# A change to a kernel

A Trainium2 kernel in raw Bass. Each change is traced through the code before it is run; then its result is given, and at the end why.

## The inputs

From the reference program:

~~~python
D_MODEL = 1024
BATCH = 1
SEQ = 256
DEPTH = 2
N_MIXERS = 2
N_SSD_LAYERS = (DEPTH + N_MIXERS - 1) // N_MIXERS
N_MLA_LAYERS = DEPTH // N_MIXERS
N_SUBLAYERS = 3
D_FF = 2816
FFN_RES_WEIGHT = 0.5
NORM_EPS = 1e-6
SSD_EXPAND = 2
D_INNER = SSD_EXPAND * D_MODEL
SSD_HEAD_DIM = 64
SSD_HEADS = D_INNER // SSD_HEAD_DIM
SSD_GROUPS = 8
SSD_HEADS_PER_GROUP = SSD_HEADS // SSD_GROUPS
SSD_STATE = 128
SSD_CONV = 5
SSD_CHUNK = 128
SSD_CONV_CH = D_INNER + 2 * SSD_GROUPS * SSD_STATE
SSD_IN = D_INNER + SSD_CONV_CH + 2 * SSD_HEADS
SSD_NORM_GROUP = D_INNER // SSD_GROUPS
MLA_HEADS = 16
MLA_Q_LORA = 384
MLA_KV_LORA = 256
MLA_NOPE = 64
MLA_ROPE = 32
MLA_V = 64
MLA_QK = MLA_NOPE + MLA_ROPE
MLA_IN = MLA_Q_LORA + MLA_KV_LORA + MLA_ROPE
ROPE_THETA = 10000.0
ATTN_Q_BLOCK = 128
MAX_POS_OFFSET = 1024
MIX_WIDTH = D_MODEL
RWKV_WIDTH = MIX_WIDTH // 2
HEAD_SIZE = 64
RWKV_HEADS = RWKV_WIDTH // HEAD_SIZE
DECAY_LORA = 64
AAA_LORA = 64
MV_LORA = 32
GATE_LORA = 128
def setup_inputs(seed=0):
    out = dict(first_inputs(seed))
    for name, value in second_inputs(seed + 1).items():
        if name != "x":
            out[name + "_2"] = value
    return out
def setup_inputs(seed=0):
    import zlib
    import numpy as np
    out = dict(_drawn_inputs(seed))
    spreads = {}
    factors = {'ssd_conv_b': 4.225,
     'ssd_d': 7.223,
     'mla_q_norm_g': 8.0,
     'mla_kv_norm_g': 4.238,
     'mla_q_head_g': 8.0,
     'mla_k_head_g': 8.0,
     'ada_b_2': 5.023,
     'ln1_g_2': 8.0,
     'w_up_2': 64.0,
     'a0_2': 6.565,
     'a_up_2': 7.354,
     'vres_down_2': 8.0,
     'vres_mu_2': 8.0,
     'vres_v0_2': 34.729,
     'vres_up_2': 8.0,
     'k_k_2': 64.0,
     'k_a_2': 8.0,
     'r_k_2': 7.165,
     'lnx_g_2': 64.0,
     'lnx_b_2': 64.0,
     'pool_scale_2': 64.0,
     'ln2_g_2': 64.0,
     'lnf_g_2': 31.035,
     'w0_2': 8.0,
     'peer_q_2': 4.028,
     'peer_keys_2': 4.54,
     'peer_u_2': 4.454,
     'peer_v_2': 3.638}
    for name, (base, spread) in spreads.items():
        noise = np.random.default_rng([zlib.crc32(name.encode()), seed]).standard_normal(out[name].shape)
        drawn = base * np.exp(spread * noise) if base else spread * noise
        out[name] = jnp.asarray(drawn.astype(out[name].dtype))
    for name, factor in factors.items():
        out[name] = (out[name] * factor).astype(out[name].dtype)
    return out
~~~

## The kernel

This version passes the check below. Parts that the changes do not touch are left out, as marked.

~~~python
from contextlib import ExitStack
import numpy as np
import concourse.bass as bass
from concourse import mybir
F32 = mybir.dt.float32
BF16 = mybir.dt.bfloat16
I32 = mybir.dt.int32
U32 = mybir.dt.uint32
ALU = mybir.AluOpType
ACT = mybir.ActivationFunctionType
AX = mybir.AxisListType
P = 128
D = 1024
T = 256
DT = D // P
TT = T // P
FF = 2816
FT = FF // P
# ... lines 19 to 22 left out
MH, NOPE, ROPE, QK, MV = 16, 64, 32, 96, 64
# ... lines 24 to 26 left out
CH = 16
NCH = T // CH
GN_EPS = 64e-5
# ... lines 30 to 35 stand in the diff
    def add(name, count):
# ... lines 37 to 59 stand in the diff
BASE, NBLOCKS = stream_plan()
COLS = {}
def _cols():
    n = 0
    for name, k in [
        ("c", 8), ("c_2", 8), ("norm_g", 48), ("b_mod", 144), ("ada_b", 96), ("ln1", 16), ("ln2", 16), ("lnf", 8),
# ... lines 66 to 73 left out
NCOLS = _cols()
CONSTS = {}
def _consts():
    n = 0
    for name, k in [("ident", P), ("ones", P), ("iota", P), ("half", P), ("mask4", 4 * P), ("maskn", 2 * P),
                    ("restart", T), ("recip", 4 * T), ("rope", QK), ("causal", 2 * P)]:
        CONSTS[name] = (n, k)
        n += k
    return n
# ... lines 83 to 89 stand in the diff
    "ssd_exp", "ssd_m", "ssd_y", "ssd_yev", "ssd_yz", "ssd_ysq", "ssd_ysum", "ssd_ysqrt", "ssd_yn",
    "mla_w", "mla_latsq", "mla_latsum", "mla_latsqrt", "mla_lat", "mla_proj", "mla_pev", "mla_kpe", "mla_sq",
    "mla_sum", "mla_sqrt", "mla_qkn", "mla_rot", "mla_rope", "mla_angr", "mla_ang", "mla_logit", "mla_max", "mla_exp",
    "mla_prob", "mla_pt", "mla_pts", "mla_o", "mla_oev",
    "rw_w", "rw_shift", "rw_lo", "rw_lora", "rw_gates", "rw_vres", "rw_vresa", "rw_kksq", "rw_kksum", "rw_kksqrt",
    "rw_ld", "rw_exps", "rw_feat", "rw_zeroed", "rw_tr", "rw_trev", "rw_mat", "rw_matev", "rw_neu", "rw_neuev",
    "rw_x", "rw_xev", "rw_pq", "rw_pqev", "rw_gh", "rw_ghev", "rw_zy", "rw_zyev", "rw_step", "rw_state",
    "rw_y", "rw_yall", "rw_mean", "rw_cent", "rw_zpad", "rw_var", "rw_sd", "rw_bonus", "rw_bon", "rw_mix", "rw_pool", "rw_pl",
# ... lines 98 to 109 stand in the diff
        h = sb("h", [P, DT, T])
        vfirst = sb("vfirst", [P, 4, T])
        cols = sb("cols", [P, NCOLS])
        kept = sb("kept", [P, KEPT])
        ident, ones, iota, half = (kept[:, i * P:(i + 1) * P] for i in range(4))
# ... lines 115 to 121 stand in the diff
        PS = ctx.enter_context(nc.psum_tensor("psum", [P, 8, 512], F32))
        acc = PS[:, 4:8, :].rearrange("p b (s t) -> p (b s) t", s=2)
        sil = work[:, 0:1024].rearrange("p (b t) -> p b t", b=4)
        gat = work[:, 1024:2048].rearrange("p (b t) -> p b t", b=4)
        SQ = AR[:, 120:128, :]
        ATF = AR[:, 0:FT, :]
        def col(name, k=0, n=1):
            return cols[:, COLS[name] + k:COLS[name] + k + n]
        def const(name):
            s, n = CONSTS[name]
            return consts_d[:, s:s + n]
# ... lines 133 to 138 left out
        EV, n_ev = {}, 0
        for name, count in (("ssd_z", ZT), ("ssd_xbc", XBCT), ("ssd_dt", 1), ("mla_in", 6), (("mix_in", 0), 18),
                            (("peer_q", 0), 16), (("mix_in", 1), 19), (("peer_q", 1), 16)):
# ... lines 142 to 147 stand in the diff
        DTF, AF, SF, AUX = (AR[0:64, 80 + i, :] for i in range(4))
        NST = AR[:, 84, 0:128].rearrange("p (a b) -> p a b", a=TT)
        DTT = AR[:, 84, 128:256].rearrange("p (a b) -> p a b", a=TT)
# ... lines 151 to 158 left out
        IDB = ctx.enter_context(nc.sbuf_tensor("ident_bf16", [P, P], BF16))
# ... lines 160 to 171 left out
        STAT = AR[:, 30, :]
# ... lines 173 to 219 left out
        block = ctx.enter_context(nc.Block())
        @block.sync
        def _(sp):
            sp.dma_start(cols[:, :], cols_d).then_inc(sem["loads"], 16)
            sp.dma_start(x[:, :, :], x_d).then_inc(sem["loads"], 16)
            sp.dma_start(kept[:, :], consts_d[:, 0:KEPT]).then_inc(sem["loads"], 16)
            for s in range(RING):
                sp.dma_start(ring[:, s, :], stream[s]).then_inc(slot_full[s], 16)
            full = (NBLOCKS - RING) // RING
            with sp.Fori(0, full) as i:
                for s in range(RING):
                    sp.wait_ge(sem["block_used"], i * RING + (s + 1))
                    sp.dma_start(ring[:, s, :], stream[i * RING + (s + RING)]).then_inc(slot_full[s], 16)
            for n in range((full + 1) * RING, NBLOCKS):
                sp.wait_ge(sem["block_used"], n - RING + 1)
                sp.dma_start(ring[:, n % RING, :], stream[n]).then_inc(slot_full[n % RING], 16)
            sp.wait_ge(sem["out_ready"], DT)
            sp.dma_start(out_d, h[:, :, :]).then_inc(sem["out_done"], 16)
            sp.wait_ge(sem["out_done"], 16)
        @block.tensor
        def _(pe):
# ... lines 241 to 260 stand in the diff
                    mm = pe.matmul(PS[:, 2, 0:T], ones, SQ[:, d, :], start=(d == 0), stop=(d == DT - 1))
                mm.then_inc(sem["norm_sum"], 1)
            def h_in(s):
# ... lines 264 to 267 left out
            def add_rows(w, rhs):
                for d in range(DT):
                    mm = pe.matmul(acc[:, d, :], w[:, d, :], rhs, start=False, stop=False, skip_group_check=True)
                return mm
            def ffn(s, f):
                h_in(s)
                base = BASE["ffn", f]
                def pair(n, k, i):
                    for half_ in range(2):
                        w = arrived(base + n + half_, i)
                        if half_ == 0:
                            pe.wait_ge(sem["ffn_a"], i * 4 + (FT * f + k - 1 + PRIME - 2))
                        for d in range(DT):
                            mm = pe.matmul(PS[:, k % 2, half_ * T:(half_ + 1) * T], w[:, d, :], h[:, d, :],
                                           start=(d == 0), stop=(d == DT - 1))
                        mm.then_inc(sem["block_used"], 1)
                with pe.Fori(0, FT // 4) as i:
                    for k in range(4):
                        pair(2 * k, k, i)
                for k in range(FT // 4 * 4, FT):
                    pair(2 * k, k, 0)
                open_acc()
                rows = base + 2 * FT
                with pe.Fori(0, FT // 8) as i:
                    for k in range(8):
                        w = arrived(rows + k, i)
                        pe.wait_ge(sem["ffn_a"], i * 8 + (FT * f + k + 1 + PRIME - 2))
                        add_rows(w, ATF[:, i * 8 + k, :]).then_inc(sem["block_used"], 1)
                for k in range(FT // 8 * 8, FT):
                    w = arrived(rows + k)
                    pe.wait_ge(sem["ffn_a"], FT * f + k + 1 + PRIME - 2)
                    add_rows(w, ATF[:, k, :]).then_inc(sem["block_used"], 1)
            def project(first, count, ev, width=P, rows=0):
                if ev + PRIME > 0:
                    pe.wait_ge(sem["proj_evac"], ev + PRIME)
                def one(k, i):
                    w = arrived(first + k, i)
                    pe.wait_ge(sem["proj_evac"], i * 8 + (ev + k - 1 + PRIME))
                    for d in range(DT):
                        mm = pe.matmul(PS[rows:rows + width, k % 2, 0:T], w[:, d, 0:width],
                                       h[:, d, :], start=(d == 0), stop=(d == DT - 1))
                    mm.then_inc(sem["block_used"], 1)
                if count // 8:
                    with pe.Fori(0, count // 8) as i:
# ... lines 312 to 315 left out
            def out_project(first, rhs, ktiles=8):
                for d in range(DT):
                    for b in range(ktiles // 8):
                        w = arrived(first + d * (ktiles // 8) + b)
                        for k in range(8):
                            mm = pe.matmul(acc[:, d, :], w[:, k, :], rhs(8 * b + k), start=(b == 0 and k == 0),
                                           stop=(b == ktiles // 8 - 1 and k == 7))
                        mm.then_inc(sem["block_used"], 1)
            def ssd():
                h_in(1)
                b0 = BASE["ssd_in"]
# ... lines 327 to 383 left out
                for g in range(SSD_GROUPS):
                    pe.wait_ge(sem["ssd_ysq"], 1)
                    for j in range(2):
                        mm = pe.matmul(acc[:, g, :], ones, AR[:, 16 + 2 * g + j, :], start=(j == 0), stop=(j == 1))
                mm.then_inc(sem["ssd_ysum"], 1)
                pe.wait_ge(sem["ssd_yn"], ZT)
                out_project(BASE["ssd_out"], lambda k: Y[:, k, :], 16)
            def mla():
                h_in(4)
                b0 = BASE["mla_in"]
                project(b0, 5, EV["mla_in"])
                w = arrived(b0 + 5)
                pe.wait_ge(sem["proj_evac"], EV["mla_in"] + 5 + PRIME)
                for d in range(DT):
                    mm = pe.matmul(PS[64:96, 1, 0:T], w[:, d, 0:ROPE], h[:, d, :], start=(d == 0), stop=(d == DT - 1))
                mm.then_inc(sem["block_used"], 1)
                pe.wait_ge(sem["mla_latsq"], 1)
                for k in range(3):
                    pe.matmul(PS[:, 1, 0:T], ones, SQM[:, k, :], start=(k == 0), stop=(k == 2))
                for k in range(2):
                    mm = pe.matmul(PS[:, 1, T:2 * T], ones, SQM[:, 3 + k, :], start=(k == 0), stop=(k == 1))
# ... lines 405 to 428 left out
                for n in range(16):
# ... lines 430 to 432 left out
                    pe.matmul(PS[0:QK, n % 2, :], ones[0:QK, 0:QK], flat(SQM[0:QK, 2 * (n % 8):2 * (n % 8) + 2, :]),
# ... lines 434 to 477 left out
                out_project(BASE["mla_out"], lambda k: OT[:, k, :])
            def rwkv(l):
                h_in(6 + 2 * l)
                project(BASE["mix_in", l], 18, EV["mix_in", l])
                if l == 1:
                    w = arrived(BASE["mix_in", 1] + 18)
                    pe.wait_ge(sem["proj_evac"], EV["mix_in", 1] + 18 + PRIME)
                    for d in range(DT):
                        mm = pe.matmul(PS[0:32, 0, 0:T], w[:, d, 0:32], h[:, d, :], start=(d == 0), stop=(d == DT - 1))
                    mm.then_inc(sem["block_used"], 1)
# ... lines 488 to 493 left out
                for m in range(4):
                    pe.matmul(acc[:, m, :], WUP[64:128, m * P:(m + 1) * P], LO[64:128, :], start=True, stop=True)
                for m in range(4):
                    mm = pe.matmul(acc[:, 4 + m, :], GUP[:, m * P:(m + 1) * P], GD, start=True, stop=True)
# ... lines 498 to 635 left out
                out_project(BASE["mix_out", l], lambda k: YR[:, k, :] if k < 4 else PL[:, k - 4, :])
            def peer(l):
                h_in(7 + 2 * l)
                project(BASE["peer_q", l], 16, EV["peer_q", l])
# ... lines 640 to 658 left out
                with pe.Fori(0, T // 8) as i:
# ... lines 660 to 668 left out
                base = BASE["uv", l]
                def down(n, j, i):
                    w = arrived(base + n, i)
                    pe.wait_ge(sem["pe_gelu"], i * 4 + (NK * l + j - 1 + PRIME))
                    for d in range(DT):
                        mm = pe.matmul(PS[:, j % 2, 0:T], w[:, d, :], h[:, d, :], start=(d == 0), stop=(d == DT - 1))
                    mm.then_inc(sem["block_used"], 1)
                def up(n, j, i):
                    w = arrived(base + n, i)
                    pe.wait_ge(sem["pe_gated"], i * 4 + (NK * l + j + 1 + PRIME))
                    add_rows(w, gat[:, j % 4, :]).then_inc(sem["block_used"], 1)
                down(0, 0, 0)
                whole = (NK - 1) // 4
                with pe.Fori(0, whole) as i:
                    for k in range(4):
                        down(1 + 2 * k, k + 1, i)
                        up(2 + 2 * k, k, i)
                for j in range(4 * whole, NK - 1):
# ... lines 687 to 704 stand in the diff
        def _(act):
            chain = [0]
            def link(ins):
                chain[0] += 1
                ins.then_inc(sem["act_chain"], 1)
                act.wait_ge(sem["act_chain"], chain[0])
            def ready(n, i=0):
                act.wait_ge(sem["block_used"], i * RING + (n + 1))
            def norm_squares(s):
                for d in range(DT):
                    if s:
                        act.wait_ge(sem["x_upd"], 8 * (s - 1) + d + 1)
                    act.activation(SQ[:, d, :], x[:, d, :], ACT.Square).then_inc(sem["norm_sq"], 1)
                act.wait_ge(sem["norm_var"], s + 1)
                act.activation(rs[:, :], rv[:, :], ACT.Sqrt).then_inc(sem["norm_sqrt"], 1)
# ... lines 720 to 726 stand in the diff
                def gate(k, i):
                    act.wait_ge(sem["block_used"], i * 8 + (base + 2 * k + 2))
                    act.activation(sil[:, k % 4, :], PS[:, k % 2, 0:T], ACT.Silu).then_inc(sem["ffn_silu"], 1)
                with act.Fori(0, FT // 4) as i:
                    for k in range(4):
                        gate(k, i)
                for k in range(FT // 4 * 4, FT):
                    gate(k, 0)
            def ssd():
                b0 = BASE["ssd_in"]
                with act.Fori(0, ZT // 8) as i:
                    for k in range(8):
                        ready(b0 + k, i)
                        act.activation(Z[:, i * 8 + k, :], PS[:, k % 2, 0:T], ACT.Silu)\
                           .then_inc(sem["proj_evac"], 1)
                with act.Fori(0, XBCT // 8) as i:
                    for k in range(8):
                        ready(b0 + ZT + k, i)
# ... lines 745 to 747 left out
                        act.activation(AR[:, i * 8 + (16 + k), :], CVA[:, k % 4, :], ACT.Silu,
                                       bias=cols[:, bass.ds(i * 8 + (COLS["conv_b"] + k), 1)], scale=1.0)\
                           .then_inc(sem["conv_silu"], 1)
                ready(b0 + ZT + XBCT)
                act.activation(AUX, PS[0:64, 0, 0:T], ACT.Abs, bias=col("dt_bias")[0:64, :], scale=1.0)
                act.activation(DTF, PS[0:64, 0, 0:T], ACT.Relu, bias=col("dt_bias")[0:64, :], scale=1.0)\
                   .then_inc(sem["proj_evac"], 1)
                act.wait_ge(sem["proj_evac"], EV["ssd_dt"] + 1 + PRIME)
                link(act.activation(eps[0:64, 2:3], col("a_log")[0:64, :], ACT.Exp))
                act.activation(AUX, AUX, ACT.Exp, scale=-1.0).then_inc(sem["ssd_abs"], 1)
# ... lines 758 to 764 left out
                act.activation(flat(NST), PS[:, 0, 0:P], ACT.Copy, scale=-1.0)
# ... lines 766 to 770 left out
                for n in range(2 * SSD_HEADS):
# ... lines 772 to 776 left out
                    act.activation(EXB[:, n % 2, 0:T], PS[:, n % 2, 0:T], ACT.Exp, bias=NST[:, u, main:main + 1], scale=1.0)
                    act.activation(EXB[:, n % 2, T:T + P], PS[:, n % 2, T:T + P], ACT.Exp, bias=NST[:, u, other:other + 1],
                                   scale=1.0).then_inc(sem["ssd_exp"], 1)
# ... lines 780 to 783 left out
            def mla():
                b0 = BASE["mla_in"]
                for k in range(5):
                    ready(b0 + k)
                    act.activation(AR[:, 24 + k, :], PS[:, k % 2, 0:T], ACT.Copy)\
                       .then_inc(sem["proj_evac"], 1)
                ready(b0 + 5)
# ... lines 791 to 824 left out
                for n in range(MH + 1):
                    if n < MH:
# ... lines 827 to 829 left out
                        for q in range(TT):
                            e = act.activation(PROB[:, n % 2, q, :], PS[:, n % 2, q * T:(q + 1) * T], ACT.Exp,
                                               bias=STAT[:, 8 * n + 2 + q:8 * n + 3 + q], scale=QK ** -0.5,
# ... lines 833 to 840 left out
            def rwkv(l):
                first, shifted = BASE["mix_in", l], 14 * l
                act.wait_ge(sem["rw_zpad"], l + 1)
                for n in range(18 + l):
                    ready(first + n)
# ... lines 846 to 859 left out
                for m in range(4):
                    e = act.activation(LD[:, m, :], PS[:, m // 2, (m % 2) * T:(m % 2 + 1) * T], ACT.Sigmoid,
                                       bias=col("w0", 4 * l + m), scale=1.0)
                e.then_inc(sem["rw_gates"], 1)
                for m in range(4):
                    e = act.activation(AA[:, m, :], acc[:, m, :], ACT.Sigmoid, bias=col("a0", 4 * l + m), scale=1.0)
                e.then_inc(sem["rw_gates"], 1)
                act.activation(flat(GG), flat(acc[:, 4:8, :]), ACT.Copy).then_inc(sem["rw_gates"], 1)
                if l == 1:
                    act.wait_ge(sem["rw_vres"], 1)
                    for m in range(4):
                        e = act.activation(S0[:, m, :], PS[:, m // 2, (m % 2) * T:(m % 2 + 1) * T], ACT.Sigmoid,
                                           bias=col("vres_v0", m), scale=1.0)
# ... lines 873 to 877 left out
                act.activation(flat(EM), flat(LL), ACT.Exp, scale=-1.0)
# ... lines 879 to 881 left out
            def peer(l):
                for n in range(16):
                    ready(BASE["peer_q", l] + n)
# ... lines 885 to 895 left out
                with act.Fori(0, T // 8) as i:
                    for k in range(2):
                        act.wait_ge(sem["pe_w"], i * 2 + (64 * l + k + 1 + 2))
                        act.activation(WALL[:, bass.ds(i * 8 + 4 * k, 4), :].rearrange("p a b -> p (a b)"), PS[:, k, :], ACT.Copy)\
                           .then_inc(sem["pe_wev"], 1)
                base = BASE["uv", l]
                def gelu(j, i):
                    act.wait_ge(sem["block_used"], i * 8 + (base + max(1, 2 * j)))
# ... lines 904 to 906 left out
                with act.Fori(0, NK // 4 - 1) as i:
# ... lines 908 to 916 left out
            act.wait_ge(sem["inits"], 4)
            act.wait_ge(sem["loads"], 48)
            act.activation(cond[:, :], cols[:, 0:16], ACT.Silu).then_inc(sem["cond_ready"], 1)
            for s in range(NSUB):
# ... lines 921 to 932 left out
            norm_squares(NSUB)
        @block.vector
        def _(dve):
            chain = [0]
            def link(ins):
                chain[0] += 1
                ins.then_inc(sem["dve_chain"], 1)
                dve.wait_ge(sem["dve_chain"], chain[0])
            def ready(n):
                dve.wait_ge(sem["block_used"], n + 1)
            def inverse_root(r, v, t):
                link(dve.reciprocal(r, r))
# ... lines 945 to 974 stand in the diff
                def product(k, i):
                    dve.wait_ge(sem["ffn_silu"], i * 4 + (FT * f + k + 1))
# ... lines 977 to 988 stand in the diff
                    for k in range(8):
                        o = CVA[:, k % 4, :]
                        dve.wait_ge(sem["proj_evac"], i * 8 + (EV["ssd_xbc"] + k + 1 + PRIME))
                        dve.wait_ge(sem["conv_silu"], i * 8 + (k - 3 + PRIME))
                        for j in range(CONV):
                            w = cols[:, bass.ds(i * 40 + (cw + 5 * k + j), 1)]
                            src = PADS[:, k % 4, j:j + T]
                            if j == 0:
                                ins = dve.tensor_scalar(o, src, w, None, ALU.mult)
                            else:
                                dve.wait_ge(sem["conv_step"], i * 40 + (5 * k + j))
                                ins = dve.scalar_tensor_tensor(o, src, w, o, ALU.mult, ALU.add)
                            ins.then_inc(sem["conv_step"], 1)
# ... lines 1002 to 1019 left out
                def out_pair(p):
                    dve.wait_ge(sem["ssd_y"], 2 * p + 2)
                    dve.scalar_tensor_tensor(Y[:, p, :], XS[:, p, :], col("ssd_d", p), PS[:, 4 + p % 2, 0:T], ALU.mult, ALU.add)\
# ... lines 1023 to 1043 left out
                dve.tensor_scalar(flat(CM), flat(acc), 1.0 / 256, EPS, ALU.mult, ALU.add).then_inc(sem["ssd_var"], 1)
                dve.wait_ge(sem["ssd_ysqrt"], 1)
                inverse_root(flat(BM), flat(CM), flat(AR[:, 16:24, :]))
# ... lines 1047 to 1053 stand in the diff
                c3 = 2 * np.pi - c1 - c2
                pi = float(np.float32(np.pi))
                magic = 12582912.0
                link(dve.tensor_copy(ANG[:, 1, :], ANG[:, 0, :].bitcast(I32)))
                link(dve.tensor_scalar(ANG[:, 1, :], ANG[:, 1, :], col("freq")[0:QK, :], None, ALU.mult))
                link(dve.tensor_scalar(ANG[:, 2, :], ANG[:, 1, :], 1.0 / (2 * np.pi), magic, ALU.mult, ALU.add))
# ... lines 1060 to 1063 left out
                link(dve.tensor_scalar(ANG[:, 2, :], ANG[:, 1, :], np.pi / 2, None, ALU.add))
                link(dve.tensor_scalar(ANG[:, 3, :], ANG[:, 2, :], pi, -2 * np.pi, ALU.is_gt, ALU.mult))
# ... lines 1066 to 1072 left out
                for k in range(5):
                    e = dve.scalar_tensor_tensor(AR[:, 24 + k, :], AR[:, 24 + k, :], col("q_norm", k) if k < 3 else col("kv_norm", k - 3),
# ... lines 1075 to 1081 left out
                for n in range(16):
# ... lines 1083 to 1089 left out
                    dve.scalar_tensor_tensor(two, two, col("q_head" if n < 8 else "k_head")[0:QK, :], r, ALU.mult, ALU.mult)\
# ... lines 1091 to 1101 left out
                for n in range(MH + 3):
# ... lines 1103 to 1114 left out
                            e = dve.tensor_scalar(p, p, STAT[:, c + 6 + q:c + 7 + q], None, ALU.mult)
                        e.then_inc(sem["mla_prob"], 1)
                    if n >= 3 and n % 2 == 1 and (n - 3) // 2 < 8 and n - 3 < MH:
# ... lines 1118 to 1124 stand in the diff
                for n in list(range(14)) + [18] * l:
                    rows = 32 if n == 18 else P
                    z = ZPAD[0:rows, n % 4, :]
# ... lines 1128 to 1130 left out
                    mu = col("vres_mu")[0:32, :] if n == 18 else col("mu", 14 * l + n)
# ... lines 1132 to 1146 left out
                link(dve.tensor_scalar(flat(LD), flat(LD), -float(np.exp(-0.5)), None, ALU.mult))
# ... lines 1148 to 1225 left out
                for n in range(4, 8):
# ... lines 1227 to 1229 left out
                    dve.tensor_scalar(to[:, :, 0:64], src, col("even"), None, ALU.mult)
                    dve.tensor_scalar(to[:, :, 64:128], src, col("odd"), None, ALU.mult).then_inc(sem["rw_trev"], 1)
# ... lines 1232 to 1265 left out
                link(dve.tensor_tensor(YR, YR, bc(V4("lnx_g"), T), ALU.mult))
                link(dve.tensor_tensor(YR, YR, bc(V4("lnx_b"), T), ALU.add))
                link(dve.tensor_tensor(flat(YR), flat(YR), flat(S1), ALU.add))
# ... lines 1269 to 1275 stand in the diff
                link(e)
                for v, s, o, ix in groups:
                    dve.max_index(ix[:, 0:8], o[:, 0:8], v)
# ... lines 1279 to 1286 left out
            def peer(l):
# ... lines 1288 to 1324 left out
                with dve.Fori(0, T // 8) as i:
                    for k in range(2):
                        dve.wait_ge(sem["pe_w"], i * 2 + (64 * l + k - 1 + 2))
                        for j in range(4):
                            t = bass.ds(i * 8 + (4 * k + j), 1)
                            dve.tensor_scalar(OHI[:, k, j, :], iota, ijg[:, 0, t], ijg[:, 2, t], ALU.is_equal, ALU.mult)
                            e = dve.tensor_scalar(OHJ[:, k, j, :], iota, ijg[:, 1, t], None, ALU.is_equal)
                        e.then_inc(sem["pe_oh"], 1)
                with dve.Fori(0, NK // 4) as i:
# ... lines 1334 to 1345 stand in the diff
                    ssd()
                elif s == 4:
                    mla()
# ... lines 1349 to 1352 left out
            normed(NSUB)
        @block.gpsimd
        def _(pool):
            chain = [0]
            def link(ins):
# ... lines 1358 to 1363 stand in the diff
            pool.wait_ge(sem["aux_loads"], 16)
# ... lines 1365 to 1377 stand in the diff
                pool.dma_start(WUP, lora_d[l]).then_inc(sem["rw_w"], 16)
                pool.dma_start(GUP, gup_d[l]).then_inc(sem["rw_w"], 16)
                pool.dma_start(POOLW, pool_d[l]).then_inc(sem["rw_w"], 16)
                if l == 1:
                    pool.dma_start(VUP[0:32, :], vup_d).then_inc(sem["rw_w"], 16)
# ... lines 1383 to 1398 left out
                pool.wait_ge(sem["x_upd"], 8 * (7 + 2 * l))
                pool.dma_start(KEYS, keys_d[l]).then_inc(sem["pe_keys"], 16)
def _columns(v, n):
    return np.ascontiguousarray(v.reshape(n, P).T)
def _square(v):
    out = np.zeros((P, 1), np.float32)
    out[:v.size, 0] = v.reshape(-1)
    return out
def _blocks(w):
    k, n = w.shape
    m = -(-n // P)
    if m * P != n:
        w = np.concatenate([w, np.zeros((k, m * P - n), w.dtype)], axis=1)
    return w.reshape(k // 1024, 8, P, m, P).transpose(3, 0, 2, 1, 4).reshape(-1, P, 1024)
def _constants():
    c = np.zeros((P, NCONST), np.float32)
    i = np.arange(P)
    def put(name, v):
        s, n = CONSTS[name]
        c[:v.shape[0], s:s + n] = v
    put("ident", np.eye(P, dtype=np.float32))
    put("ones", np.ones((P, P), np.float32))
    put("iota", np.broadcast_to(i.astype(np.float32), (P, P)))
    put("half", (i[:, None] // HS == i[None, :] // HS).astype(np.float32))
    same = i[:, None] // CH == i[None, :] // CH
    strict = (same & (i[:, None] < i[None, :])).astype(np.float32)
    incl = (same & (i[:, None] <= i[None, :])).astype(np.float32)
    put("mask4", np.concatenate([strict, incl, strict, incl], axis=1))
    put("maskn", np.concatenate([strict.T, strict.T], axis=1))
    put("restart", np.broadcast_to((np.arange(T) % CH != 0).astype(np.float32), (P, T)))
    rope = np.zeros((QK, QK), np.float32)
    for j in range(ROPE // 2):
        rope[NOPE + ROPE // 2 + j, NOPE + j] = -1.0
        rope[NOPE + j, NOPE + ROPE // 2 + j] = 1.0
    put("rope", rope)
    put("causal", np.concatenate([np.where(i[:, None] <= i[None, :], 0, NEG), np.where(i[:, None] >= i[None, :], 0, NEG)],
                                 axis=1).astype(np.float32))
    pos = np.arange(1, T + 1, dtype=np.float32)
    put("recip", np.broadcast_to(np.concatenate([1.0 / np.minimum(pos, w) for w in (2, 4, 8, 16)]).astype(np.float32), (P, 4 * T)))
    return c
def kernel(**inputs):
    import concourse.bacc as bacc
# ... lines 1441 to 1463 stand in the diff
        put(("peer_q", l), _blocks(a["peer_q_2"][l]))
        b = BASE["uv", l]
        u = a["peer_u_2"][l].reshape(NK, NK, 8, P).transpose(1, 3, 2, 0).reshape(NK, P, 1024)
        v = a["peer_v_2"][l].reshape(NK, NK, D).transpose(1, 0, 2)
        stream[b] = u[0]
        stream[b + 1:b + 2 * NK - 1:2] = u[1:]
        stream[b + 2:b + 2 * NK - 1:2] = v[:-1]
        stream[b + 2 * NK - 1] = v[-1]
    freq = np.zeros(QK, np.float32)
    inv = (10000.0 ** (-np.arange(0, ROPE, 2, dtype=np.float32) / ROPE)).astype(np.float32)
    freq[NOPE:] = np.concatenate([inv, inv])
    parity = ((np.arange(P) // CH) % 2).astype(np.float32)
    parts = {
        "c": _columns(a["c"], 8), "c_2": _columns(a["c_2"], 8), "norm_g": _columns(a["norm_g"], 48),
        "b_mod": _columns(a["b_mod"], 144), "ada_b": _columns(a["ada_b_2"], 96), "ln1": _columns(a["ln1_g_2"], 16),
        "ln2": _columns(a["ln2_g_2"], 16), "lnf": _columns(a["lnf_g_2"], 8), "dt_bias": _square(a["ssd_dt_bias"]),
        "a_log": _square(a["ssd_a_log"]),
        "conv_w": a["ssd_conv_w"][0].reshape(CONV, XBCT, P).transpose(2, 1, 0).reshape(P, XBCT * CONV),
        "conv_b": _columns(a["ssd_conv_b"], XBCT), "ssd_d": _columns(np.repeat(a["ssd_d"][0], 64), ZT),
# ... lines 1483 to 1487 left out
        "vres_mu": _square(a["vres_mu_2"]), "vres_v0": _columns(a["vres_v0_2"], 4), "freq": _square(freq),
        "even": 1.0 - parity[:, None], "odd": parity[:, None],
    }
# ... lines 1491 to 1497 stand in the diff
        "w_ukv": ukv,
        "keys": a["peer_keys_2"].reshape(2, 16, NK, P).transpose(0, 3, 1, 2),
        "pool_w": a["pool_w_2"].transpose(0, 2, 1, 3).reshape(2, P, 512),
        "lora_up": np.concatenate([a["w_up_2"], a["a_up_2"]], axis=1),
        "gate_up": a["g_up_2"], "vres_up": a["vres_up_2"][0],
    }
    arrays = {k: np.ascontiguousarray(v) for k, v in arrays.items()}
    nc = bacc.Bacc("TRN2", target_bir_lowering=False, num_devices=1)
    aps = [nc.dram_tensor(k, v.shape, mybir.dt.from_np(v.dtype), kind="ExternalInput").ap() for k, v in arrays.items()]
    out = nc.dram_tensor("out", (P, DT, T), F32, kind="ExternalOutput").ap()
    build(nc, *aps, out)
    r = run(nc, [arrays], core_ids=[0])
    return np.ascontiguousarray(r.results[0]["out"].transpose(2, 1, 0).reshape(1, T, D))
~~~

## The check

Each version is built for the chip and then run in the instruction-level simulator with its race detector on. The run must end, and the outputs must be finite and agree with the reference within bounds. A version can fail by a data race, a semaphore race, a deadlock, NaN or inf, wrong values, a read of memory that it has not written, or a refusal by the build. The simulator fills memory that was never written with NaN and refuses most reads of bytes that still belong to an earlier tile.

## Change 1, to the kernel above

~~~diff
--- before.py
+++ after.py
@@ -30,6 +30,8 @@
 PH, NK, TOPK = 8, 128, 16
 NSUB = 10
 RING = 8
+MOD_GROUPS = {0: (1, 2), 2: (3, 4, 5), 3: (6, 7), 5: (8, 9)}
+MOD_RING = 4
 NEG = -1e30
 def stream_plan():
     base, n = {}, 0
@@ -37,23 +39,19 @@
         nonlocal n
         base[name] = n
         n += count
+    add("mod0", 24)
     for i in range(2):
-        add(("mod", 3 * i), 24)
         add(("ffn", 2 * i), 3 * FT)
-        add(("mod", 3 * i + 1), 24)
         if i == 0:
             add("ssd_in", ZT + XBCT + 1)
             add("ssd_out", 2 * DT)
         else:
             add("mla_in", 6)
             add("mla_out", DT)
-        add(("mod", 3 * i + 2), 24)
         add(("ffn", 2 * i + 1), 3 * FT)
     for l in range(2):
-        add(("mod", 6 + 2 * l), 24)
         add(("mix_in", l), 18 + l)
         add(("mix_out", l), DT)
-        add(("mod", 7 + 2 * l), 24)
         add(("peer_q", l), 2 * PH)
         add(("uv", l), 2 * NK)
     return base, n
@@ -83,7 +81,7 @@
 NCONST = _consts()
 KEPT = 4 * P
 SIGNALS = (
-    "block_used", "loads", "aux_loads", "inits", "cond_ready", "mod_cols",
+    "block_used", "loads", "aux_loads", "inits", "cond_ready", "mod_acc", "mod_sum", "mod_cols",
     "norm_sq", "norm_sum", "norm_var", "ssd_var", "mla_latvar", "mla_var", "rw_kkvar", "rw_gnvar", "norm_sqrt", "norm_scaled", "h_ready", "x_upd",
     "ffn_silu", "ffn_a", "proj_evac", "act_chain", "dve_chain", "pool_chain", "out_done", "out_ready",
     "conv_step", "conv_silu", "ssd_pads", "ssd_abs", "ssd_w", "ssd_ln", "ssd_dt", "ssd_tr", "ssd_xtok", "ssd_cb", "ssd_cb_sb", "ssd_seg",
@@ -98,12 +96,13 @@
     "pe_keys", "pe_q", "pe_sc", "pe_scev", "pe_top", "pe_exp", "pe_sm", "pe_tr", "pe_ijg",
     "pe_oh", "pe_w", "pe_wev", "pe_gelu", "pe_gated", "pe_acc",
 )
-def build(nc, stream, cols_d, consts_d, x_d, pos_d, wuq_d, wukv_d, keys_d, pool_d, lora_d, gup_d, vup_d, out_d):
+def build(nc, stream, mods, cols_d, consts_d, x_d, pos_d, wuq_d, wukv_d, keys_d, pool_d, lora_d, gup_d, vup_d, out_d):
     with ExitStack() as ctx:
         def sb(name, shape, dt=F32):
             return ctx.enter_context(nc.sbuf_tensor(name, shape, dt))
         sem = {n: ctx.enter_context(nc.semaphore(n)) for n in SIGNALS}
         slot_full = [ctx.enter_context(nc.semaphore(f"slot_full_{i}")) for i in range(RING)]
+        mod_full = [ctx.enter_context(nc.semaphore(f"mod_full_{i}")) for i in range(MOD_RING)]
         ring = sb("ring", [P, RING, 1024])
         AR = sb("arena", [P, 128, 256])
         x = sb("x", [P, DT, T])
@@ -115,7 +114,7 @@
         zeros = sb("zeros", [P, 512], BF16)
         eps = sb("eps", [P, 4])
         cond = sb("cond", [P, 16])
-        modc = sb("modc", [P, 24])
+        modc = sb("modc", [P, NSUB, 24])
         rs, rv, rt = (sb(n_, [P, T]) for n_ in ("rs", "rv", "rt"))
         work = sb("work", [P, 2048])
         ijg = sb("ijg", [P, 3, T])
@@ -142,6 +141,8 @@
             EV[name] = n_ev
             n_ev += count
         PRIME = 4
+        MODSUM = AR[:, 66:102, :].rearrange("p a b -> p (a b)").rearrange("p (n k) -> p n k", n=9)
+        MODRING = [AR[:, a:a + 4, :].rearrange("p a b -> p (a b)") for a in (22, 26, 106, 110)]
         Z, XS, BM, CM = AR[:, 0:16, :], AR[:, 16:32, :], AR[:, 32:40, :], AR[:, 40:48, :]
         XTOK = AR[:, 48:64, :].rearrange("p (a b) t -> p a (b t)", a=TT)
         Y = AR[:, 64:80, :]
@@ -241,20 +242,17 @@
             def arrived(n, i=0):
                 pe.wait_ge(slot_full[n % RING], (i + (n // RING + 1)) * 16)
                 return ring[:, n % RING, :].rearrange("p (k c) -> p k c", k=8)
-            def mod_columns(s):
+            def mod_columns(s, j):
                 if s == 0:
-                    pe.wait_ge(sem["cond_ready"], 1)
+                    pe.wait_ge(sem["block_used"], 24)
                 else:
+                    pe.wait_ge(sem["mod_acc"], 24 * s)
+                if s and j < 2:
                     pe.wait_ge(sem["mod_cols"], s)
-                base = BASE["mod", s]
-                c0 = 0 if s < 6 else 8
-                with pe.Fori(0, 3) as i:
-                    for k in range(8):
-                        w = arrived(base + k, i)
-                        for d in range(DT):
-                            mm = pe.matmul(PS[:, 3, bass.ds(i * 8 + k, 1)], w[:, d, :], cond[:, c0 + d:c0 + d + 1],
-                                           start=(d == 0), stop=(d == DT - 1))
-                        mm.then_inc(sem["block_used"], 1)
+                for m in range(24):
+                    mm = pe.matmul(PS[:, 3, j * 24 + m:j * 24 + m + 1], MODSUM[:, 3 * j + m // 8, m % 8 * P:(m % 8 + 1) * P],
+                                   ones[:, 0:1], start=True, stop=True)
+                mm.then_inc(sem["mod_sum"], 1)
             def norm_sum(s):
                 for d in range(DT):
                     pe.wait_ge(sem["norm_sq"], 8 * s + d + 1)
@@ -687,18 +685,25 @@
                     down(1 + 2 * j, j + 1, 0)
                     up(2 + 2 * j, j, 0)
                 up(2 * NK - 1, NK - 1, 0)
+            def begin(s):
+                group = (0,) if s == 0 else MOD_GROUPS.get(s - 1, ())
+                if group:
+                    mod_columns(s, 0)
+                norm_sum(s)
+                for j in range(1, len(group)):
+                    mod_columns(s + j, j)
+                if len(group) > 1:
+                    pe.wait_ge(sem["mod_cols"], s + len(group))
             pe.wait_ge(sem["inits"], 4)
             pe.wait_ge(sem["loads"], 48)
             for i in range(2):
                 for s, stage in ((3 * i, lambda: ffn(3 * i, 2 * i)), (3 * i + 1, ssd if i == 0 else mla),
                                  (3 * i + 2, lambda: ffn(3 * i + 2, 2 * i + 1))):
-                    mod_columns(s)
-                    norm_sum(s)
+                    begin(s)
                     stage()
             for l in range(2):
                 for s, stage in ((6 + 2 * l, rwkv), (7 + 2 * l, peer)):
-                    mod_columns(s)
-                    norm_sum(s)
+                    begin(s)
                     stage(l)
             norm_sum(NSUB)
         @block.scalar
@@ -720,7 +725,7 @@
             def shift(s):
                 for d in range(DT):
                     act.wait_ge(sem["norm_scaled"], 8 * s + d + 1)
-                    act.activation(h[:, d, :], h[:, d, :], ACT.Identity, bias=modc[:, d:d + 1], scale=1.0)\
+                    act.activation(h[:, d, :], h[:, d, :], ACT.Identity, bias=modc[:, s, d:d + 1], scale=1.0)\
                        .then_inc(sem["h_ready"], 1)
             def ffn(f):
                 base = BASE["ffn", f]
@@ -945,30 +950,51 @@
                 link(dve.scalar_tensor_tensor(t, r, -0.5, v, ALU.mult, ALU.mult))
                 link(dve.tensor_tensor(t, t, r, ALU.mult))
                 link(dve.scalar_tensor_tensor(r, t, 1.5, r, ALU.add, ALU.mult))
-            def mod_columns(s):
-                if s:
-                    dve.wait_ge(sem["x_upd"], 8 * s)
-                ready(BASE["mod", s] + 23)
+            def first_products():
+                dve.wait_ge(sem["cond_ready"], 1)
+                for n in range(24):
+                    t, d = divmod(n, 8)
+                    dve.wait_ge(slot_full[n % RING], (n // RING + 1) * 16)
+                    w, out = ring[:, n % RING, :], MODSUM[:, t, :]
+                    if d == 0:
+                        ins = dve.tensor_scalar(out, w, cond[:, 0:1], None, ALU.mult)
+                    else:
+                        dve.wait_ge(sem["block_used"], n)
+                        ins = dve.scalar_tensor_tensor(out, w, cond[:, d:d + 1], out, ALU.mult, ALU.add)
+                    ins.then_inc(sem["block_used"], 1)
+            def mod_products(f, d, t):
+                first = 24 * (MOD_GROUPS[f][0] - 1)
+                c, slot, out = cond[:, (0 if f < 3 else 8) + d:][:, 0:1], MODRING[d % MOD_RING], MODSUM[:, t, :]
+                dve.wait_ge(mod_full[d % MOD_RING], t * 32 + (first // MOD_RING + d // MOD_RING + 1) * 16)
+                if d == 0:
+                    ins = dve.tensor_scalar(out, slot, c, None, ALU.mult)
+                else:
+                    dve.wait_ge(sem["mod_acc"], t * 8 + (first + d))
+                    ins = dve.scalar_tensor_tensor(out, slot, c, out, ALU.mult, ALU.add)
+                ins.then_inc(sem["mod_acc"], 1)
+            def mod_columns(s, j):
+                dve.wait_ge(sem["mod_sum"], s + 1)
                 bias = col("b_mod", 24 * s, 24) if s < 6 else col("ada_b", 24 * (s - 6), 24)
                 g = col("norm_g", 8 * s, 8) if s < 6 else col("ln1" if s % 2 == 0 else "ln2", 8 * ((s - 6) // 2), 8)
-                dve.tensor_tensor(modc[:, :], PS[:, 3, 0:24], bias, ALU.add).then_inc(sem["mod_cols"], 1)
+                m = modc[:, s, :]
+                dve.tensor_tensor(m, PS[:, 3, 24 * j:24 * j + 24], bias, ALU.add).then_inc(sem["mod_cols"], 1)
                 dve.wait_ge(sem["mod_cols"], s + 1)
-                link(dve.scalar_tensor_tensor(modc[:, 8:16], modc[:, 8:16], 1.0, g, ALU.add, ALU.mult))
+                link(dve.scalar_tensor_tensor(m[:, 8:16], m[:, 8:16], 1.0, g, ALU.add, ALU.mult))
                 if s in (0, 2, 3, 5):
-                    link(dve.tensor_scalar(modc[:, 16:24], modc[:, 16:24], 0.5, None, ALU.mult))
+                    link(dve.tensor_scalar(m[:, 16:24], m[:, 16:24], 0.5, None, ALU.mult))
             def normed(s):
                 dve.wait_ge(sem["norm_sum"], s + 1)
                 dve.tensor_scalar(rv[:, :], PS[:, 2, 0:T], 1.0 / D, EPS, ALU.mult, ALU.add).then_inc(sem["norm_var"], 1)
                 dve.wait_ge(sem["norm_sqrt"], s + 1)
                 inverse_root(rs[:, :], rv[:, :], rt[:, :])
                 for d in range(DT):
-                    g = modc[:, 8 + d:9 + d] if s < NSUB else col("lnf", d)
+                    g = modc[:, s, 8 + d:9 + d] if s < NSUB else col("lnf", d)
                     dve.scalar_tensor_tensor(h[:, d, :], x[:, d, :], g, rs[:, :], ALU.mult, ALU.mult)\
                        .then_inc(sem["norm_scaled" if s < NSUB else "out_ready"], 1)
-            def residual(last):
+            def residual(s, last):
                 for d in range(DT):
                     ready(last(d | 1))
-                    dve.scalar_tensor_tensor(x[:, d, :], acc[:, d, :], modc[:, 16 + d:17 + d], x[:, d, :], ALU.mult, ALU.add)\
+                    dve.scalar_tensor_tensor(x[:, d, :], acc[:, d, :], modc[:, s, 16 + d:17 + d], x[:, d, :], ALU.mult, ALU.add)\
                        .then_inc(sem["x_upd"], 1)
             def ffn(f):
                 base = BASE["ffn", f]
@@ -977,12 +1003,18 @@
                     dve.wait_ge(sem["block_used"], i * 8 + (base + 2 * k + 2))
                     dve.tensor_tensor(ATF[:, i * 4 + k, :], sil[:, k % 4, :], PS[:, k % 2, T:2 * T], ALU.mult)\
                        .then_inc(sem["ffn_a"], 1)
+                s = (0, 2, 3, 5)[f]
                 with dve.Fori(0, FT // 4) as i:
                     for k in range(4):
                         product(k, i)
+                        mod_products(s, 2 * k, i)
+                        mod_products(s, 2 * k + 1, i)
                 for k in range(FT // 4 * 4, FT):
                     product(k, 0)
-                residual(lambda d: base + 3 * FT - 1)
+                with dve.Fori(FT // 4, 3 * len(MOD_GROUPS[s])) as t:
+                    for d in range(8):
+                        mod_products(s, d, t)
+                residual(s, lambda d: base + 3 * FT - 1)
             def ssd():
                 cw = COLS["conv_w"]
                 with dve.Fori(0, XBCT // 8) as i:
@@ -1047,7 +1079,7 @@
                 for k in range(ZT):
                     dve.scalar_tensor_tensor(Y[:, k, :], Y[:, k, :], col("ssd_g", k), BM[:, k // 2, :], ALU.mult, ALU.mult)\
                        .then_inc(sem["ssd_yn"], 1)
-                residual(lambda d: BASE["ssd_out"] + 2 * d + 1)
+                residual(1, lambda d: BASE["ssd_out"] + 2 * d + 1)
             def mla():
                 dve.wait_ge(sem["mla_w"], 64)
                 c1, c2 = 6.28125, 1.93500518798828125e-3
@@ -1118,7 +1150,7 @@
                         p = (n - 3) // 2
                         dve.wait_ge(sem["mla_o"], 2 * p + 2)
                         dve.tensor_copy(OT[:, p, :], PS[:, 4 + p % 2, 0:T]).then_inc(sem["mla_oev"], 1)
-                residual(lambda d: BASE["mla_out"] + d)
+                residual(4, lambda d: BASE["mla_out"] + d)
             def rwkv(l):
                 shifted = 14 * l
                 V4 = lambda name: col(name, 4 * l, 4)
@@ -1269,7 +1301,7 @@
                 dve.wait_ge(sem["rw_pl"], l + 1)
                 dve.tensor_tensor(PL, PS[:, 6:8, :].rearrange("p a (b t) -> p (a b) t", b=2), bc(V4("pool_scale"), T), ALU.mult)
                 dve.tensor_tensor(flat(YR), flat(YR), flat(GG), ALU.mult).then_inc(sem["rw_mix"], 1)
-                residual(lambda d: BASE["mix_out", l] + d)
+                residual(6 + 2 * l, lambda d: BASE["mix_out", l] + d)
             def top16(groups):
                 for v, s, o, ix in groups:
                     e = dve.max(o[:, 0:8], v)
@@ -1334,12 +1366,17 @@
                     for k in range(4):
                         dve.wait_ge(sem["pe_gelu"], i * 4 + (NK * l + k + 1 + PRIME))
                         dve.tensor_tensor(gat[:, k, :], sil[:, k, :], WALL[:, :, i * 4 + k], ALU.mult).then_inc(sem["pe_gated"], 1)
-                residual(lambda d: BASE["uv", l] + 2 * NK - 1)
+                residual(7 + 2 * l, lambda d: BASE["uv", l] + 2 * NK - 1)
             dve.wait_ge(sem["inits"], 4)
             dve.wait_ge(sem["loads"], 48)
+            first_products()
             for s in range(NSUB):
-                mod_columns(s)
+                group = (0,) if s == 0 else MOD_GROUPS.get(s - 1, ())
+                if group:
+                    mod_columns(s, 0)
                 normed(s)
+                for j in range(1, len(group)):
+                    mod_columns(s + j, j)
                 if s in (0, 2, 3, 5):
                     ffn((0, 2, 3, 5).index(s))
                 elif s == 1:
@@ -1358,6 +1395,18 @@
                 chain[0] += 1
                 ins.then_inc(sem["pool_chain"], 1)
                 pool.wait_ge(sem["pool_chain"], chain[0])
+            def mod_loads(f):
+                if f == 0:
+                    pool.wait_ge(sem["inits"], 4)
+                else:
+                    pool.wait_ge(sem["x_upd"], 8 * f)
+                first, blocks = 24 * (MOD_GROUPS[f][0] - 1), 24 * len(MOD_GROUPS[f])
+                for slot in range(MOD_RING):
+                    pool.dma_start(MODRING[slot], mods[first + slot]).then_inc(mod_full[slot], 16)
+                with pool.Fori(0, blocks // MOD_RING - 1) as i:
+                    for slot in range(MOD_RING):
+                        pool.wait_ge(sem["mod_acc"], i * MOD_RING + (first + slot + 1))
+                        pool.dma_start(MODRING[slot], mods[i * MOD_RING + (first + slot + MOD_RING)]).then_inc(mod_full[slot], 16)
             pool.memset(zeros[:, :], 0.0).then_inc(sem["inits"], 1)
             pool.memset(AR[:, 101:106, :].rearrange("p a b -> p (a b)"), 0.0).then_inc(sem["inits"], 1)
             pool.dma_start(CMASK, const("causal")).then_inc(sem["aux_loads"], 16)
@@ -1365,13 +1414,17 @@
             pool.tensor_copy(CMB, CMASK).then_inc(sem["inits"], 1)
             pool.wait_ge(sem["loads"], 48)
             pool.tensor_copy(IDB[:, :], ident).then_inc(sem["inits"], 1)
+            mod_loads(0)
             pool.wait_ge(sem["x_upd"], 16)
             pool.dma_start(WUQ, wuq_d).then_inc(sem["mla_w"], 16)
             pool.dma_start(WUKV, wukv_d).then_inc(sem["mla_w"], 16)
             pool.dma_start(RPM, const("rope")[0:QK, :]).then_inc(sem["mla_w"], 16)
             pool.dma_start(ANG[:, 0, :].bitcast(I32), pos_d[0:1, :].to_broadcast([QK, T])).then_inc(sem["mla_w"], 16)
+            mod_loads(2)
+            mod_loads(3)
             pool.wait_ge(sem["proj_evac"], EV["mla_in"] + 6 + PRIME)
             pool.tensor_copy(KH[64:96, :, :], rep(KPE[64:96, :], MH)).then_inc(sem["mla_kpe"], 1)
+            mod_loads(5)
             for l in range(2):
                 pool.wait_ge(sem["x_upd"], 8 * (6 + 2 * l))
                 pool.dma_start(RC, consts_d[:, CONSTS["mask4"][0]:CONSTS["mask4"][0] + RCN]).then_inc(sem["rw_w"], 16)
@@ -1441,23 +1494,22 @@
     from concourse.bass_utils import run_bass_kernel_spmd as run
     a = {k: np.asarray(v) for k, v in inputs.items()}
     stream = np.empty((NBLOCKS, P, 1024), np.float32)
+    mods = np.concatenate([a[n][i].reshape(DT, P, -1, D).transpose(2, 0, 1, 3).reshape(-1, P, D)
+                           for n in ("w_mod", "ada_w_2") for i in range(2)])
     def put(name, blocks):
         stream[BASE[name]:BASE[name] + len(blocks)] = blocks
     for i in range(2):
-        for s in range(3):
-            put(("mod", 3 * i + s), _blocks(a["w_mod"][i][:, s * 3072:(s + 1) * 3072]))
         for s in range(2):
             b = BASE["ffn", 2 * i + s]
             stream[b:b + 2 * FT:2] = _blocks(a["ffn_w_gate"][i, s])
             stream[b + 1:b + 2 * FT:2] = _blocks(a["ffn_w_up"][i, s])
             stream[b + 2 * FT:b + 3 * FT] = a["ffn_w_down"][i, s].reshape(FT, P, 1024)
+    put("mod0", mods[:24])
     put("ssd_in", _blocks(a["ssd_w_in"][0]))
     put("ssd_out", _blocks(a["ssd_w_out"][0]))
     put("mla_in", _blocks(a["mla_w_in"][0]))
     put("mla_out", _blocks(a["mla_w_out"][0]))
     for l in range(2):
-        for s in range(2):
-            put(("mod", 6 + 2 * l + s), _blocks(a["ada_w_2"][l][:, s * 3072:(s + 1) * 3072]))
         w = a["w_in_2"][l]
         put(("mix_in", l), _blocks(w if l == 0 else np.concatenate([w, a["vres_down_2"][0]], axis=1)))
         put(("mix_out", l), _blocks(a["w_out_2"][l]))
@@ -1491,7 +1543,7 @@
     cols = np.concatenate([parts[n] for n in COLS], axis=1).astype(np.float32)
     ukv = a["mla_w_ukv"][0].reshape(2, P, MH, 2, 64).transpose(1, 0, 3, 2, 4).reshape(P, 2, 2048)
     arrays = {
-        "stream": stream, "columns": cols, "constants": _constants(),
+        "stream": stream, "mod_weights": mods[24:], "columns": cols, "constants": _constants(),
         "x_in": a["x"][0].reshape(T, DT, P).transpose(2, 1, 0),
         "positions": a["positions"],
         "w_uq": a["mla_w_uq"][0].reshape(3, P, MH * QK).transpose(1, 0, 2),
~~~

### Trace

1. Hunks in order.
 - Constants: `MOD_GROUPS`, `MOD_RING = 4`; the stream loses its per-sublayer mod blocks and keeps `mod0` (24 blocks, first).
 - Semaphores `mod_acc`, `mod_sum`, four `mod_full`; new argument `mods`.
 - `modc` grows to [P, 10, 24] (864 more bytes per partition).
 - `MODSUM` is arena rows 66..101, `MODRING` rows 22..29 and 106..113.
 - PE `mod_columns(s, j)`: 24 one-column matmuls into PSUM bank 3, columns 24j..24j+23, then `mod_sum`.
 - PE `begin(s)` replaces the `mod_columns`/`norm_sum` pairs.
 - ACT `shift` indexes `modc[:, s]`.
 - DVE: `first_products`, `mod_products`, `mod_columns(s, j)`, `residual(s, last)`, new loops in `ffn`, group logic in the main loop.
 - Pool: `mod_loads` for f = 0, 2, 3, 5.
 - Host: `mods` of 240 blocks, the first 24 to the stream, 216 to DRAM.

2. First group, DVE reading the stream ring. Block n waits `slot_full[n % RING]` for (n//8+1)*16. Trip n=0 waits 16 on slot 0; n=9 waits 32 on slot 1; n=23 waits 48 on slot 7. Sync refills slot s only at `block_used >= i*8+s+1`, so each count is exact. For d > 0 the accumulation waits `block_used >= n`, which covers its predecessor. PE waits `block_used` 24 before `mod_columns(0, 0)`, so DVE and PE increments of that semaphore do not interleave. Later bases still start after 24 blocks.

3. Does the multiplication layout agree? `mods` is indexed (column group of 1024, k-tile d, row, column). Block 8t+d of a group goes to `MODSUM[:, t, :]` with weight `cond[d]`, or `cond[8 + d]` for f = 3 and 5. The matmul takes 128 columns `m % 8` of `t = 3j + m // 8` against `ones[:, 0:1]`, summing over partitions. That gives modulation column m, as before. The operands are fp32 SBUF, with a 128x1 output: legal.

4. Ring counts for the later loads. `first` is 0, 48, 120, 168 for f = 0, 2, 3, 5. `mod_full` waits `t*32 + (first//4 + d//4 + 1)*16`: f=0,t=0,d=0 gives 16; d=7 gives 32; f=2,t=8,d=7 gives 256+(12+2)*16 = 480, which is block 119 on slot 3, the 30th load. It matches. Pool refills at `mod_acc >= i*4+first+slot+1`, after the slot's read. DVE loops: t = 0..4 interleaved with the 20 looped products, then t = 5..3*len-1. The totals 48, 72, 48, 48 match the loads, so no wait starves.

5. Arena lifetimes. In ffn `ATF` holds rows 0..21 and `SQ` 120..127; the new rows are disjoint. The init memset of rows 101..105 touches row 101, but f=0 uses only t=0..5 (rows 66..89), so those zeros survive to ssd. `Y` (64..79) and `DTF` (80..) are written after DVE has passed `mod_columns(2, 1)`. The rows of `WUQ`, `WUKV` and `ANG`, loaded at `x_upd` 16, are left out; nothing is settled there.

6. Group (1, 2), PSUM bank 3. PE `mod_columns(1, 0)` waits `mod_acc` 24 and `mod_cols` 1; `mod_columns(2, 1)` waits `mod_acc` 48 and `mod_cols` 2. The latter means DVE has finished `dve.tensor_tensor(m, PS[:, 3, 24*j:...], bias, ...)` for s=1. PE writes and DVE reads of bank 3 alternate.

7. Group (3, 4, 5), with j reaching 2. PE: s=3,j=0 waits `mod_acc` 72 and `mod_cols` 3. s=4,j=1 waits `mod_acc` 96 and `mod_cols` 4. s=5,j=2: does anything order it after DVE's read for s=4? The guard is `if s and j < 2: pe.wait_ge(sem["mod_cols"], s)`, so j=2 skips it. Its one remaining wait is `mod_acc` 120, which DVE reached in ffn s=2, before residual 2. PE therefore runs on after the matmul that raises `mod_sum` to 5 and writes `PS[:, 3, 48:72]`.

8. The DVE side of the same moment: `mod_columns(4, 1)` waits `mod_sum >= 5`, then reads `PS[:, 3, 24:48]`. The columns are disjoint, but bank 3 is 2 KiB per partition and both accesses cover all 128 partitions. The Trainium skill on PSUM says a TensorE write and a VectorE read on the same bank and quadrant at once collide even at disjoint columns, and must be guarded by bank. PE has 24 matmuls to issue immediately, while DVE is released by that same increment. The closing wait `mod_cols >= s + len(group)` comes after the writes. Nothing orders the pair: a bank conflict.

9. Next group, at s=4. `MOD_GROUPS.get(3)` is (6, 7), yet both engines use only its length: `mod_columns(s, 0)` and `mod_columns(s + j, j)` mean sublayers 4 and 5 again. DVE's `mod_sum >= 5` is already met (the count is 6), as is its `mod_cols >= 5`. So it may read bank 3 while PE rewrites columns 0..23, and it reads `m[:, 8:16]` straight after writing it. The latter is a same-engine read-after-write with no effective semaphore, which the VectorE page says is unsafe. These are further unordered accesses.

10. Values after that. Sums for sublayers 6, 7 are stored into `modc[:, 4]` and `modc[:, 5]` with biases of 4 and 5. At s=6, `MOD_GROUPS.get(5)` is (8, 9), so sublayers 6 and 7 receive the sums of 8 and 9. `modc[:, 8]` and `modc[:, 9]` are never written, although `normed(8)` reads them. Wrong values at 4, then an unwritten read at 8, both later than step 7.

11. Could a hang come first? At s=4 the PE waits are `mod_acc` 96 and `mod_cols` 4, then 6 at the end, all met. No wait blocks before the conflict of step 7.

12. Weighing: the earliest fault is the missing `mod_cols` wait at s=5, j=2, before sublayer 3. PE writes bank 3 while DVE reads it. The stale waits at s=4 race again; the misindexed groups and unwritten `modc` follow. The forecast is a data race of the PSUM bank kind. The main doubt is the left-out arena rows, which cannot rescue the version.

Verdict before the run: it fails with a data race (chance of passing: 2 in 100).

### Result

The version failed with a data race.

~~~text
PsumBankConflict: PSUM bank conflict (core 0): DVE READ(psum) and the earlier PE WRITE(psum) both use PSUM bank 3, partitions 0-31, and nothing orders them: the earlier instruction is PE instruction #2133 and engine DVE is only synchronized with PE instructions through #2124.
Prior Instruction I-2018 :  PE Matmult out=[dt.float32@psum_set+1592:[[4096, 128], [1, 1]]] in=[dt.float32@kept_set+128:[[512, 128], [1, 1]], dt.float32@arena_set+24064:[[32768, 128], [1, 128]]] start_tensor_calc=True stop_tensor_calc=True tile_size=(128, 128) tile_position=(0, 0) 
Current Instruction I-9795 : DVE TensorTensor wait:S[mod_sum]>=5 out=[dt.float32@modc_set+96:[[240, 128], [1, 24]]] in=[dt.float32@psum_set+1560:[[4096, 128], [1, 24]], dt.float32@cols_set+160:[[677, 128], [1, 24]]] op=AluOpType.add  update:S[mod_cols]++1
~~~

## Trying a fix

Steps 7 and 8: column 1592 is 1536+48+8, PE's ninth matmul for `j=2`; DVE's 1560 is `j=1`, `mod_sum` 5. Every j needs the `mod_cols` wait. Steps 9 and 10 need `group[j]`. Rwkv's Pool loads likely need `MODSUM` read first.

~~~diff
--- before.py
+++ after.py
@@ -248,5 +248,5 @@
                 else:
                     pe.wait_ge(sem["mod_acc"], 24 * s)
-                if s and j < 2:
+                if s:
                     pe.wait_ge(sem["mod_cols"], s)
                 for m in range(24):
@@ -689,10 +689,10 @@
                 group = (0,) if s == 0 else MOD_GROUPS.get(s - 1, ())
                 if group:
-                    mod_columns(s, 0)
+                    mod_columns(group[0], 0)
                 norm_sum(s)
                 for j in range(1, len(group)):
-                    mod_columns(s + j, j)
+                    mod_columns(group[j], j)
                 if len(group) > 1:
-                    pe.wait_ge(sem["mod_cols"], s + len(group))
+                    pe.wait_ge(sem["mod_cols"], group[-1] + 1)
             pe.wait_ge(sem["inits"], 4)
             pe.wait_ge(sem["loads"], 48)
@@ -1374,8 +1374,8 @@
                 group = (0,) if s == 0 else MOD_GROUPS.get(s - 1, ())
                 if group:
-                    mod_columns(s, 0)
+                    mod_columns(group[0], 0)
                 normed(s)
                 for j in range(1, len(group)):
-                    mod_columns(s + j, j)
+                    mod_columns(group[j], j)
                 if s in (0, 2, 3, 5):
                     ffn((0, 2, 3, 5).index(s))
@@ -1428,4 +1428,5 @@
             for l in range(2):
                 pool.wait_ge(sem["x_upd"], 8 * (6 + 2 * l))
+                pool.wait_ge(sem["mod_sum"], 10)
                 pool.dma_start(RC, consts_d[:, CONSTS["mask4"][0]:CONSTS["mask4"][0] + RCN]).then_inc(sem["rw_w"], 16)
                 pool.dma_start(WUP, lora_d[l]).then_inc(sem["rw_w"], 16)
~~~

Each PE group now waits for DVE's preceding bank 3 read. Sublayers are summed once each in order 0 to 9, so `mod_sum` and `mod_cols` end at 10 and `mod_acc` 144 to 216 matches the loads. Pool's wait for 10 needs nothing from rwkv, so it should not deadlock. The remaining risk is arena overlap in left-out lines after sublayer 3, where the failed run never arrived. Chance of passing: 85 in 100.

The patched version passed the check.

The run confirms that the patched version passes with all four hunks together: the `mod_cols` guard, the `group[j]` indices on PE and on DVE, and the Pool wait. None was tested alone or on a chip. "Every j needs the `mod_cols` wait" is too wide: at j = 0 the `mod_acc` wait already follows DVE's earlier bank reads. The Pool wait for `mod_sum` 10 guesses at left-out arena rows. No run shows it needed, and it gives up overlap of rwkv loads with those sums.

## Why change 1 failed

The Trainium skill on PSUM gives the rule: two engines on one bank and quadrant need ordering, even at disjoint columns. Before the change PE waited for `mod_cols` s at every sublayer after 0, so each write followed DVE's read.

The second fault has its own rule: a list keyed by the sublayer whose ffn loads it need not begin at the next one, so both engines must take the sublayer from the list.

The skill says the chip does not arbitrate an overlap: it raises `PSUM_COLLISION` and reads mostly return wrong data. On a chip the result could thus be wrong (not run).

The trace in hindsight. The forecast was right. Steps 7 and 8 decided it, and they hold. The trace's numbers recount: 480 for block 119, and 240 - 24 = 216 floats, or 864 bytes. Step 11 lists s = 4 incompletely, leaving out the j = 1 waits for `mod_acc` 120 and `mod_cols` 5; both are met.

Steps 9 and 10 named a second fault, the group indices; no run shows its effect, since the failing run stopped before it. The patched version does not have it. Step 10 has one slip: `normed(8)` reads only `modc[:, 8]`, and it is `normed(9)` that reads `modc[:, 9]`. Step 5 left the arena rows of `WUQ`, `WUKV` and `ANG` open on left-out lines; the patched version shows only that the simulator does not object to them.

To carry over. When several results are packed into one PSUM bank at different columns, check that each access by one engine is ordered, before or after and by any chain of waits, against every access by another engine to the same bank and quadrant. Trace every group member, including the one an index guard exempts.
